# A change to a kernel

A Trainium2 kernel in raw Bass. Each change is traced through the code before it is run; then its result is given, and at the end why.

## The inputs

From the reference program:

~~~python
D_MODEL = 2048
BATCH = 1
SEQ = 256
DEPTH = 2
HEAD_DIM = 128
N_HEADS = D_MODEL // HEAD_DIM
D_MIX = N_HEADS * HEAD_DIM
FOX_HEADS = N_HEADS // 2
NSA_HEADS = N_HEADS - FOX_HEADS
NSA_KV_HEADS = 2
NSA_GROUP = NSA_HEADS // NSA_KV_HEADS
CMP_BLOCK = 32
CMP_STRIDE = 16
SEL_BLOCK = 64
SEL_TOPK = 16
WINDOW = 512
Q_BLOCK = 128
SEL_Q_CHUNK = 16
D_FF = 5632
CONV_WIDTH = 3
ROPE_THETA = 10000.0
FORGET_BIAS_INIT = 3.0
FORCE_BONUS = 1000.0
NEG_INF = -1e30
TINY = 1e-30
EPS = 1e-6
D_IN = 3 * FOX_HEADS * HEAD_DIM + FOX_HEADS + NSA_HEADS * HEAD_DIM + 6 * NSA_KV_HEADS * HEAD_DIM + 3 * NSA_HEADS
kernel_name = "hymba_fox_nsa_convffn_adaln"
_drawn_inputs = setup_inputs
def setup_inputs(seed: int = 0) -> dict:
    key = jax.random.key(seed)
    ks = jax.random.split(key, 20)
    f32 = jnp.float32
    nrm = lambda k, shape, sc: jax.random.normal(k, shape, f32) * sc
    L, D, HD = DEPTH, D_MODEL, HEAD_DIM
    return {
        "x": nrm(ks[0], (BATCH, SEQ, D), 1.0),
        "c": nrm(ks[1], (BATCH, D), 1.0),
        "attn_norm_g": 1.0 + nrm(ks[2], (L, D), 0.01),
        "ffn_norm_g": 1.0 + nrm(ks[3], (L, D), 0.01),
        "w_ada": nrm(ks[4], (L, D, 6 * D), 0.5 * D ** -0.5),
        "b_ada": nrm(ks[5], (L, 6 * D), 0.01),
        "w_in": nrm(ks[6], (L, D, D_IN), D ** -0.5),
        "b_fgate": FORGET_BIAS_INIT + nrm(ks[7], (L, FOX_HEADS), 0.5),
        "cmp_pos_k": nrm(ks[8], (L, CMP_BLOCK, HD), 0.02),
        "cmp_pos_v": nrm(ks[9], (L, CMP_BLOCK, HD), 0.02),
        "w_cmp1_k": nrm(ks[10], (L, CMP_BLOCK * HD, HD), (CMP_BLOCK * HD) ** -0.5),
        "w_cmp2_k": nrm(ks[11], (L, HD, HD), HD ** -0.5),
        "w_cmp1_v": nrm(ks[12], (L, CMP_BLOCK * HD, HD), (CMP_BLOCK * HD) ** -0.5),
        "w_cmp2_v": nrm(ks[13], (L, HD, HD), HD ** -0.5),
        "w_out": nrm(ks[14], (L, D_MIX, D), D_MIX ** -0.5),
        "w_up": nrm(ks[15], (L, D, 2 * D_FF), D ** -0.5),
        "conv_w": nrm(ks[16], (L, CONV_WIDTH, 2 * D_FF), CONV_WIDTH ** -0.5),
        "conv_b": nrm(ks[17], (L, 2 * D_FF), 0.01),
        "w_down": nrm(ks[18], (L, D_FF, D), D_FF ** -0.5),
        "final_norm_g": 1.0 + nrm(ks[19], (D,), 0.01),
    }
def setup_inputs(seed=0):
    import zlib
    import numpy as np
    out = dict(_drawn_inputs(seed))
    spreads = {}
    factors = {'attn_norm_g': 8.0,
     'ffn_norm_g': 8.0,
     'b_ada': 3.967,
     'cmp_pos_k': 8.0,
     'cmp_pos_v': 30.48,
     'conv_b': 8.0,
     'final_norm_g': 34.213}
    for name, (base, spread) in spreads.items():
        noise = np.random.default_rng([zlib.crc32(name.encode()), seed]).standard_normal(out[name].shape)
        drawn = base * np.exp(spread * noise) if base else spread * noise
        out[name] = __import__('jax').numpy.asarray(drawn.astype(out[name].dtype))
    for name, factor in factors.items():
        out[name] = (out[name] * factor).astype(out[name].dtype)
    return out
~~~

## The kernel

This version passes the check below. Parts that the changes do not touch are left out, as marked.

~~~python
from contextlib import ExitStack
import numpy as np
import concourse.bass as bass
from concourse import mybir
ALU = mybir.AluOpType
ACT = mybir.ActivationFunctionType
AX = mybir.AxisListType
F32 = mybir.dt.float32
F32R = mybir.dt.float32r
P = 128
D = 2048
T = 256
TB = T // P
KT = D // P
DEPTH = 2
HD = 128
FOX = 8
NSA = 8
KV = 2
GROUP = NSA // KV
FF = 5632
FT = FF // P
D_IN = 3 * FOX * HD + FOX + NSA * HD + 6 * KV * HD + 3 * NSA
NG0 = D_IN - 3 * NSA
FF0 = 3 * FOX * HD
CB, CS = 32, 16
NC = (T - CB) // CS + 1
SCALE = 1.0 / float(np.sqrt(HD))
ROOT = float(np.sqrt(HD))
EPS = 1e-6
NEG = -1e30
TINY = 1e-30
ZQ, ZK, ZV = 0, FOX, 2 * FOX
ZNQ = 3 * FOX
ZKC, ZVC, ZKS, ZVS, ZKW, ZVW = (ZNQ + NSA + KV * n for n in range(6))
ZT = ZNQ + NSA + 6 * KV
SLOTS = 4
ASLOTS = 4
HSLOTS = 2
BANKS = 4
CHUNKS = 6 * D // 512
PRE_CUTS = (1, 2, 3)
LEAD = 2
HIDDEN = (2, 4, 6, 7)
V_GA, V_GF = 0, KT
V_CW = 2 * KT
V_CB = V_CW + 2 * FT * 3
V_BF = V_CB + 2 * FT
V_L = V_BF + FOX
V_FIN = DEPTH * V_L
V_C = V_FIN + KT
V_BA = V_C + KT
V_N = V_BA + DEPTH * 6 * KT
M_SHA, M_SCA, M_GA, M_SHF, M_SCF, M_GF = (KT * n for n in range(6))
C_ID = 0
C_NEG = C_ID + P
C_TRI = C_NEG + P
C_COS = C_TRI + TB * T
C_SIN = C_COS + T
C_CNEG = C_SIN + T
C_C01 = C_CNEG + TB * 16
C_SEL = C_C01 + TB * 16
C_N = C_SEL + FOX
def constants():
# ... lines 65 to 69 left out
    for b in range(TB):
# ... lines 71 to 73 left out
        c[:, C_C01 + b * 16:C_C01 + b * 16 + NC] = seen
    half = HD // 2
    inv = np.float32(10000.0) ** (-np.arange(0, HD, 2, dtype=np.float32) / np.float32(HD))
    ang = (t.astype(np.float32)[:, None] * inv[None, :]).astype(np.float32).T
    c[:, C_COS:C_COS + T] = np.concatenate([np.cos(ang), np.cos(ang)])
    c[:half, C_SIN:C_SIN + T] = np.sin(ang)
    c[half:, C_SIN:C_SIN + T] = -np.sin(ang)
    for h in range(FOX):
        c[h, C_SEL + h] = 1.0
        c[32 + h, C_SEL + h] = 1.0
    return c
def tiles_of_ada(items):
    return sum({"A": 1, "P": 3}.get(x[0], 0) for x in items)
class Phase:
    def __init__(self, name, layer, iters, items, groups=0, ktiles=(), first_group=0, after=None, first_chunk=0):
        self.name, self.layer, self.iters, self.items = name, layer, iters, items
        self.groups, self.ktiles, self.first_group = groups, ktiles, first_group
        self.first_chunk = first_chunk
        self.after, self.hands_on = after, False
        if after:
            after.hands_on = True
        self.m_per = sum(x[0] == "M" for x in items)
        self.b_per = sum(x[0] == "A" for x in items)
        self.r_per = len(items) - self.b_per
        self.a_per = tiles_of_ada(items)
        self.chunks = self.b_per // KT + sum(x[0] == "P" for x in items) // (KT // 4)
def weave(groups, steps, adas=()):
    out, a = [], 0
    for n in range(groups * steps):
        out.append(("M", n // steps, n % steps))
        for _ in range(adas[n % len(adas)] if adas else 0):
            out.append(("A", a // KT, a % KT))
            a += 1
    return out
def plan():
    four = (4, 4, 4, 4)
    down = (4,) * 8 + (3,) * 4
    one = (2, 5, 5, 4)
    heads = (2, 6, 3, 5)
    half = (1, 2, 2, 2, 2, 3, 2, 2)
    ph, chunk = [], 0
    def add(name, layer, iters, items, **k):
        nonlocal chunk
        x = Phase(name, layer, iters, items, first_chunk=chunk, **k)
        chunk += x.chunks * iters
        ph.append(x)
        return x
    for l in range(DEPTH):
        if l == 0:
            add("pre", l, 4, [("P", c, r) for c in range(2) for r in range(KT // 4)])
        nsaa = add("nsaa", l, 3, weave(1, 4, () if l else one), groups=1, ktiles=four)
        items = weave(2, 4, () if l else one)
        for n in range(3, -1, -1):
            s = HIDDEN[n]
            at = items.index(("M", s // 4, s % 4)) + 1
            items.insert(at, ("W", 0, n))
        nsab = add("nsab", l, 1, items, groups=2, ktiles=four, first_group=3, after=nsaa)
        foxa = add("foxa", l, 1, weave(2, 4, half), groups=2, ktiles=four, after=nsab)
        add("foxb", l, 4, weave(1, 4, heads), groups=1, ktiles=four, first_group=2, after=foxa)
        add("outn", l, 2, weave(2, 2), groups=2, ktiles=(4, 4))
        add("outf", l, 2, weave(2, 2, () if l else (3, 5, 3, 5)), groups=2, ktiles=(4, 4))
        up = add("up", l, 11, weave(2, 4, () if l else (1, 2, 2, 3, 1, 2, 2, 3)), groups=2, ktiles=four)
        add("down", l, 4, weave(1, 12, (0, 1, 1, 2, 1, 2, 2, 2, 2, 2, 1, 0) if l
            else (1, 3, 3, 3, 3, 3, 2, 3, 3, 3, 3, 2)), groups=1, ktiles=down,
            after=up)
    assert chunk == DEPTH * CHUNKS
    s = m = a = b = g = r = 0
    kinds = []
    for x in ph:
        x.s0, x.m0, x.a0, x.b0, x.g0, x.r0 = s, m, a, b, g, r
        assert s % SLOTS == 0 and x.r_per % SLOTS == 0 and x.b_per % ASLOTS == 0
        assert m % HSLOTS == 0 and x.m_per % HSLOTS == 0
        kinds += [y[0] for y in x.items if y[0] != "A"] * x.iters
        s += x.r_per * x.iters
        r += BANKS * x.iters * x.groups * (x.name in ("outf", "down"))
        m += x.m_per * x.iters
        a += x.a_per * x.iters
        b += x.b_per * x.iters
        g += x.groups * x.iters
    return ph, kinds
def repeat(eng, start, end, body):
    if end - start == 1:
        body(start)
    elif end > start:
        with eng.Fori(start, end) as i:
            body(i)
class Chain:
    def __init__(self, eng, sem):
        self.eng, self.sem, self.base, self.k, self.i, self.per = eng, sem, 0, 0, None, 0
    def __call__(self, ins):
        ins.then_inc(self.sem, 1)
        self.k += 1
        at = self.base + self.k if self.i is None else self.i * self.per + (self.base + self.k)
        self.eng.wait_ge(self.sem, at)
    def loop(self, start, end, per, body):
        self.base, self.k = self.base + self.k, 0
        def one(i):
            self.i, self.per, self.k = i, per, 0
            self.base -= start * per
            body(i)
            self.base += start * per
            assert self.k == per, (self.k, per)
        repeat(self.eng, start, end, one)
        self.i, self.k = None, 0
        self.base += per * (end - start)
def trunk(nc, xT, par, pos, consts, w_ada, w_in, w_cmp1_k, w_cmp1_v, w_cmp2_k, w_cmp2_v,
# ... lines 180 to 188 left out
    def phase(name, l):
        return next(x for x in phases if x.name == name and x.layer == l)
    with ExitStack() as ctx:
        at = [(nc.sbuf_base + 31) // 32 * 32]
        def place(name, shape, dt=F32, offset=None):
            size = int(np.prod(shape[1:])) * 4
            if offset is None:
                offset = at[0]
                at[0] += (size + 31) // 32 * 32
            return nc.alloc_sbuf_tensor_at(name, shape, dt, offset=offset)
        def end_of(offset, shape):
            return offset + (int(np.prod(shape[1:])) * 4 + 31) // 32 * 32
# ... lines 201 to 226 left out
        def inside(name, shape, dt=F32):
            t = place(name, shape, dt, offset=cur[0])
            cur[0] = end_of(cur[0], shape)
            assert cur[0] <= arena_end, name
            return t
# ... lines 232 to 275 left out
        ps = ctx.enter_context(nc.psum_tensor("ps", [P, 8, 512], F32))
        sem = {}
        def S(name):
            if name not in sem:
                sem[name] = ctx.enter_context(nc.semaphore(name))
            return sem[name]
# ... lines 282 to 287 left out
        hi_ready, lo_ready = S("hi_ready"), S("lo_ready")
        ada_sum, mod_ready = S("ada_sum"), S("mod_ready")
        bank_full, half_out, bank_free = S("bank_full"), S("half_out"), S("bank_free")
        conv_y, conv_done, silu_done, prod_done, acthi, act_ready = (
# ... lines 292 to 310 left out
        def modc(l, tile):
            return mod[:, l * 6 * KT + tile:l * 6 * KT + tile + 1]
        def flat(tile):
            return tile.rearrange("p o t -> p (o t)")
        def rows(w, k0, kn):
            return w[k0 * P:(k0 + kn) * P, :].rearrange("(k p) n -> p k n", p=P)
        def tiles_out(x, i=None):
            n = x.iters if i is None else i
            return n * (4 * x.groups) + (BANKS + 4 * x.g0)
        def n_of(l, n):
            return (NSA + FOX) * l + n
        block = ctx.enter_context(nc.Block())
        @block.sync
        def _(sp):
            def slot_wait(s, i, x):
                if s < SLOTS:
                    return
                who, counts = {"M": (w_used, nm), "W": (w1_used, nw), "P": (pre_used, na)}[kinds[s - SLOTS]]
                c1 = counts[s - SLOTS + 1]
                if isinstance(i, int):
                    sp.wait_ge(who, c1)
                else:
                    c2 = counts[s - SLOTS + x.r_per + 1]
                    sp.wait_ge(who, (i - 1) * (c2 - c1) + c1)
            def source(x, i, item):
# ... lines 336 to 340 left out
                if kind == "P":
                    return rows(w_ada, 4 * q, 4)[:, :, bass.ds(i * 1024 + g * 512, 512)]
                k0, kn = sum(x.ktiles[:q]), x.ktiles[q]
                if x.name in ("foxa", "foxb"):
                    return rows(w_in[l], k0, kn)[:, :, bass.ds(i * (512 * x.groups) + (x.first_group + g) * 512, 512)]
                if x.name in ("nsaa", "nsab"):
                    return rows(w_in[l], k0, kn)[:, :, bass.ds(i * 512 + ((x.first_group + g) * 512 + FF0 + FOX), 512)]
                if x.name in ("outn", "outf"):
                    return rows(w_out[l], k0 + (FOX if x.name == "outn" else 0), kn)[
                        :, :, bass.ds(i * (512 * x.groups) + g * 512, 512)]
# ... lines 351 to 388 left out
        EXT = 6 * 16
        def ring_pos(x, posn):
            return sum(y[0] != "A" for y in x.items[:posn])
        def arrived(eng, x, i, posn):
            per, n = x.r_per // SLOTS, ring_pos(x, posn)
            eng.wait_ge(full[n % SLOTS], i * (32 * per) + 32 * (x.s0 // SLOTS + n // SLOTS + 1))
        def k_end(x, q):
            return sum(x.ktiles[:q + 1])
        def early_steps(x):
            if x.name not in ("nsaa", "outn", "outf", "up"):
                return []
            return [n for n, y in enumerate(x.items) if y[0] == "M"][:HSLOTS]
        def following(x):
            name, l = {"foxb": ("outn", x.layer), "outn": ("outf", x.layer), "outf": ("up", x.layer),
                       "down": ("nsaa", x.layer + 1)}.get(x.name, (None, 0))
            return phase(name, l) if name and l < DEPTH else None
        def ada_place(x, c):
            return (6, acc2) if x.name == "pre" and c == 1 else (7, acc)
        def m_pos(x, posn):
            return sum(y[0] == "M" for y in x.items[:posn])
        def m_index(x, i, posn):
            return i * x.m_per + (x.m0 + sum(y[0] == "M" for y in x.items[:posn]))
        def a_index(x, i, posn):
            return i * x.a_per + (x.a0 + tiles_of_ada(x.items[:posn]))
        @block.tensor
        def _(pe):
            pe.wait_ge(ones_ready, 1)
            pe.wait_ge(cact_ready, 1)
            def main_step(x, i, posn):
# ... lines 418 to 421 left out
                if x.name == "outn":
                    pe.wait_ge(o_done, n_of(x.layer, NSA - 1 + q))
                elif x.name == "outf":
                    pe.wait_ge(o_done, n_of(x.layer, NSA + k_end(x, q)))
                if x.name in ("nsaa", "up"):
                    pe.wait_ge(h_ready, 4 * (2 * x.layer + (x.name == "up")) + q + 1)
                if x.name == "down":
                    pe.wait_ge(act_ready, 1 + FT // 2 * x.layer + (sum(x.ktiles[:q + 1]) + 1) // 2)
                first, last = q == 0, q == len(x.ktiles) - 1
                k0, kn = sum(x.ktiles[:q]), x.ktiles[q]
                rhs = {"down": actb, "outn": ob}.get(x.name, hb)
                for b in range(BANKS):
# ... lines 434 to 444 left out
            def ada_total(x, i, posn, start=True):
                pe.wait_ge(ada_used, a_index(x, i, posn))
                if x.name == "foxa" and m_pos(x, posn) > 3:
                    pe.wait_ge(vsw_ready, x.layer + 1)
                elif x.name == "foxb" and not (isinstance(i, int) and i == 0):
# ... lines 450 to 457 left out
            def ada_half(x, i, posn):
# ... lines 459 to 461 left out
                if r == 0:
                    if not (isinstance(i, int) and i == 0):
                        pe.wait_ge(mod_ready, i * x.chunks + (c - 1))
                    pe.matmul(ps[:, bank, 0:4], ones[:], zeros[:], start=True, stop=False)
                for b in range(4):
# ... lines 467 to 471 left out
            def chunk_ends(x, posn):
                for n in range(posn + 1, len(x.items)):
                    if x.items[n][0] == "M":
                        return None
                    if x.items[n][0] == "A" and x.items[n][2] == KT - 1:
                        return n + 1
                return None
# ... lines 479 to 502 left out
            def norm(n):
                if n:
                    pe.wait_ge(sq_added, BANKS + KT * n)
                else:
                    pe.wait_ge(ss_ready, 1)
                pe.matmul(ps[:, 5, 0:T], ones[:], ssum[:], start=True, stop=True).then_inc(ssb_ready, 1)
            ident = c_sb[:, C_ID:C_ID + P]
            neg = c_sb[:, C_NEG:C_NEG + P]
            def prelude(l, step):
                if step == 0:
                    pe.wait_ge(xlo_ready, l + 1)
                    for k in range(KT):
                        pe.matmul(ps[0:32, 5, :], wxhi[:, k, :], hb[:, k, :], start=k == 0, stop=False)
                        mm = pe.matmul(ps[0:32, 5, T:2 * T], wxlo[:, k, :], hb[:, k, 0:T], start=False, stop=k == KT - 1)
                    mm.then_inc(ext_sum, 1)
                elif step == 2:
                    pe.wait_ge(esum_ready, l + 1)
                    for tb in range(TB):
                        mm = pe.transpose(ps[:, 5, tb * 32:tb * 32 + 32], esum[0:32, tb * P:(tb + 1) * P],
                                          c_sb[0:32, C_ID:C_ID + 32])
                    mm.then_inc(ext_t, 1)
                if step in HIDDEN:
                    n = HIDDEN.index(step)
                    kind, half = n // 2, n % 2
                    if step == HIDDEN[2]:
                        compressed(l, 0)
                    x = phase("nsab", l)
                    posn = x.items.index(("W", 0, n))
                    pe.wait_ge(xb_ready, 2 * l + kind + 1)
                    arrived(pe, x, 0, posn)
                    for j in range(16):
                        w = raw[:, ring_pos(x, posn) % SLOTS].rearrange("p k (j n) -> p (k j) n", n=P)[:, j, :]
                        mm = pe.matmul(ps[:, 4, 0:KV * NC], w, xb[:, kind, half * 16 + j, :],
                                       start=half == 0 and j == 0, stop=half == 1 and j == 15)
                    mm.then_inc(w1_used, 1)
                if step == 6:
                    pe.wait_ge(lf_ready, l + 1)
                    for tb in range(TB):
                        mm = pe.matmul(ps[0:FOX, 5, P:P + T], lf[:, tb, :],
                                       c_sb[:, C_TRI + tb * T:C_TRI + (tb + 1) * T],
                                       start=tb == 0, stop=tb == TB - 1)
                    mm.then_inc(cum_ready, 1)
                if step == 9:
                    compressed(l, 1)
                if step == 10:
                    pe.wait_ge(bank_free, tiles_out(phase("nsab", l)))
                    pe.wait_ge(cmpc_ready, 2 * l + 2)
                    pe.wait_ge(mod_ready, phase("foxa", l).first_chunk + phase("foxa", l).chunks - 1)
                    for n, tile in enumerate((ZVS, ZVW)):
                        for g in range(KV):
                            for tb in range(TB):
                                dst = ps[:, 6 + n, (g * TB + tb) * P:(g * TB + tb + 1) * P]
                                mm = pe.transpose(dst, z[:, tile + g, tb * P:(tb + 1) * P], ident)
                    mm.then_inc(vsw_t, 1)
            def compressed(l, kind):
                pe.wait_ge(gel_ready, 2 * l + kind + 1)
                if kind == 0:
                    mm = pe.matmul(ps[:, 6, 0:KV * NC], w2[:, 0, :], gel[:], start=True, stop=True)
                else:
                    pe.wait_ge(cmpc_ready, 2 * l + 1)
                    for g in range(KV):
                        mm = pe.matmul(ps[0:NC, 6, g * P:(g + 1) * P], gel[:, g * NC:(g + 1) * NC],
                                       w2[:, 1, :], start=True, stop=True)
                mm.then_inc(cmp_ready, 1)
            def scores(bank, q, keys, n, left=None, right=None):
                for m, (tb, kb) in enumerate(((0, 0), (1, 0), (1, 1))):
                    dst = ps[:, bank, m * P:(m + 1) * P]
                    diag = tb == kb
                    mm = pe.matmul(dst, q[:, tb * P:(tb + 1) * P], keys[:, kb * P:(kb + 1) * P],
                                   start=True, stop=not (left is not None or diag))
                    if left is not None:
                        mm = pe.matmul(dst, left[0:40, tb * P:(tb + 1) * P], right[0:40, kb * P:(kb + 1) * P],
                                       start=False, stop=not diag)
                    if diag:
                        mm = pe.matmul(dst, ident, neg, start=False, stop=True)
                return mm
            def nsa_scores(l, i, j):
                n = i * 2 + j
                if j == 0 and isinstance(i, int):
                    pe.wait_ge(cmpc_ready, 2 * l + 2)
                    pe.wait_ge(vsw_ready, l + 1)
                    pe.wait_ge(bias_ready, l + 1)
                else:
                    pe.wait_ge(p_ready, n + n_of(l, 0))
                pe.wait_ge(stage_ready, n + (NSA * l + 1))
                for tb in range(TB):
                    pe.matmul(ps[:, 5, T + P + tb * 16:T + P + tb * 16 + NC], qn[:, j, tb * P:(tb + 1) * P],
                              kcT[:, j * NC:(j + 1) * NC], start=True, stop=True)
                scores(5, qn[:, j], z[:, ZKS + j, :], n)
                scores(6, qn[:, j], z[:, ZKW + j, :], n).then_inc(s_ready, 1)
            def turn_cs(l, i, j):
                n = i * 2 + j
                pe.wait_ge(pn_ready, n + n_of(l, 1))
                if l or not (isinstance(n, int) and n == 0):
                    pe.wait_ge(ptc_ready, n * 2 + 24 * l)
                for tb in range(TB):
                    pe.transpose(ps[:, 4, tb * P:(tb + 1) * P], prc[:, tb, :], ident)
                for m in range(2):
                    mm = pe.transpose(ps[:, 4, (m + 2) * P:(m + 3) * P], pr[:, j, 0, m * P:(m + 1) * P], ident)
                mm.then_inc(pt_ready, 1)
            def turn_sw(l, i, j):
                pe.wait_ge(ptc_ready, (i * 2 + j) * 2 + (24 * l + 1))
                pe.transpose(ps[:, 4, 0:P], pr[:, j, 0, 2 * P:3 * P], ident)
                for m in range(3):
                    mm = pe.transpose(ps[:, 4, (m + 1) * P:(m + 2) * P], pr[:, j, 1, m * P:(m + 1) * P], ident)
                mm.then_inc(pt_ready, 1)
            def nsa_values(l, i, j):
# ... lines 610 to 614 left out
                if j == 0:
                    pe.wait_ge(mod_ready, i * x.chunks + (x.first_chunk + x.chunks))
                pe.matmul(ps[:, 7, 0:T], vc[0:NC, j, :], ptc[0:NC, :], start=True, stop=False)
                for u in range(2):
# ... lines 619 to 638 left out
            def fox_scores(l, h):
                pe.wait_ge(r_ready, FOX * l + h + 1)
                pe.wait_ge(p_ready, n_of(l, NSA + max(h - 1, 0)))
                pe.transpose(ps[:, 5 + h % 2, 3 * P:4 * P], z[:, ZV + h, 0:P], ident)
                scores(5 + h % 2, z[:, ZQ + h, :], z[:, ZK + h, :], h, Lb, Rb[:, h % 2, :]).then_inc(s_ready, 1)
            def fox_turn(l, h):
                pe.wait_ge(pn_ready, n_of(l, NSA + h + 1))
                pe.wait_ge(ptc_ready, 24 * l + 2 * NSA + h)
                pe.transpose(ps[:, 4, 0:P], z[:, ZV + h, P:T], ident)
                for m in range(3):
                    mm = pe.transpose(ps[:, 4, (m + 1) * P:(m + 2) * P], pr[:, h % 2, 0, m * P:(m + 1) * P], ident)
                mm.then_inc(pt_ready, 1)
            def fox_values(l, h):
                pe.wait_ge(ptc_ready, 24 * l + 2 * NSA + h + 1)
                pe.wait_ge(o_done, n_of(l, NSA + h))
                t = pt[:, h % 2]
                pe.matmul(ps[:, 7, 0:P], vf0[:, h % 4, :], t[:, 0:P], start=True, stop=True)
                pe.matmul(ps[:, 7, P:T], vf0[:, h % 4, :], t[:, P:T], start=True, stop=False)
                pe.matmul(ps[:, 7, P:T], vf1[:, h % 2, :], t[:, T:3 * P], start=False, stop=True).then_inc(pv_ready, 1)
            def fox_heads(l, step):
                for lag, part in ((3, fox_values), (2, fox_turn), (0, fox_scores)):
                    if 0 <= step - lag < FOX:
                        part(l, step - lag)
            for l in range(DEPTH):
# ... lines 663 to 666 left out
                run(phase("nsaa", l))
                run(phase("nsab", l), lambda i, step: prelude(l, step))
                run(phase("foxa", l), lambda i, step: prelude(l, 8 + step))
                run(phase("foxb", l), lambda i, step: nsa_heads(l, i, step))
                last = GROUP - 1
# ... lines 672 to 677 left out
                run(phase("outn", l), lambda i, step: fox_heads(l, 4 * i + step + LEAD))
                run(phase("outf", l), lambda i, step: fox_heads(l, FOX + LEAD) if i == 0 and step == 0 else None)
                norm(2 * l + 1)
                run(phase("up", l))
# ... lines 682 to 684 left out
        def _(act):
# ... lines 686 to 688 left out
            def split_hi(x, i, posn):
                slot, m = ring_pos(x, posn) % SLOTS, m_pos(x, posn)
                kn = x.ktiles[x.items[posn][2]]
                arrived(act, x, i, posn)
                if not (isinstance(i, int) and i == 0 and x.m0 + m < HSLOTS):
                    act.wait_ge(w_used, i * x.m_per + (x.m0 + m - HSLOTS + 1))
                act.activation(whi[:, m % HSLOTS, 0:kn, :], raw[:, slot, 0:kn, :], ACT.Copy)\
                   .then_inc(hi_ready, 1)
            def early(x):
                for posn in early_steps(x):
                    split_hi(x, 0, posn)
            def full_bank(x, i, g, b):
                if b < BANKS - 1:
                    act.wait_ge(bank_full, i * (3 * x.groups) + (3 * (x.g0 + g) + b + 1))
                else:
                    act.wait_ge(w_used, i * x.m_per + (x.m0 + (g + 1) * (x.m_per // x.groups)))
            def out_plain(x, i, g, stage):
                squares = x.name in ("outf", "down")
                if stage == 0:
                    for b in range(BANKS):
# ... lines 709 to 719 left out
            def conv_col(l, tile, n):
                return par_sb[:, bass.ds(tile * 3 + (l * V_L + V_CW + n), 1)]
            def out_conv(x, i, g, stage):
                l = x.layer
                G = i * x.groups + g
# ... lines 725 to 745 left out
            def evac(x, i, g, stage):
                (out_conv if x.name == "up" else out_plain)(x, i, g, stage)
            def run(x, beside=None):
                def body(i, first):
                    for posn, item in enumerate(x.items):
                        if item[0] == "M":
# ... lines 752 to 758 left out
                            elif q < 4 and not first:
                                evac(x, i - 1, x.groups - 1, q)
                            elif q < 4 and x.after:
                                evac(x.after, x.after.iters - 1, x.after.groups - 1, q)
                            if beside and x.name != "outn":
                                beside(i, m_pos(x, posn))
# ... lines 765 to 824 left out
            def stage(l, i, j):
                act.activation(qn[:, j, :], flat(z[:, bass.ds(i + (ZNQ + GROUP * j), 1), :]), ACT.Copy)\
                   .then_inc(stage_ready, 1)
            def nsa_exp(l, i, j):
                act.wait_ge(nb_ready, i * 2 + n_of(l, j + 1))
                act.activation(sc[:, :, 0:NC], sc[:, :, 0:NC], ACT.Exp, scale=SCALE)
                for u in (1, 2):
                    act.activation(pr[:, j, u - 1, 0:P], ps[:, 4 + u, 0:P], ACT.Exp, bias=nb[:, u, 0:1],
                                   scale=SCALE, accum_out=rs[:, u, 0:1])
                    a = act.activation(pr[:, j, u - 1, P:3 * P], ps[:, 4 + u, P:3 * P], ACT.Exp, bias=nb[:, u, 1:2],
                                       scale=SCALE, accum_out=rs[:, u, 1:2])
                a.then_inc(p_ready, 1)
            def copy_cs(l, i, j):
                act.wait_ge(pt_ready, i * 4 + (24 * l + 2 * j + 1))
                act.activation(ptc[:], ps[:, 4, 0:TB * P], ACT.Copy)
                act.activation(pt[:, 0, 0:T], ps[:, 4, T:2 * T], ACT.Copy).then_inc(ptc_ready, 1)
            def copy_sw(l, i, j):
                act.wait_ge(pt_ready, i * 4 + (24 * l + 2 * j + 2))
                act.activation(pt[:].rearrange("p u n -> p (u n)")[:, T:6 * P], ps[:, 4, :], ACT.Copy)\
                   .then_inc(ptc_ready, 1)
            def nsa_high(l, i, j):
                act.wait_ge(pv_ready, i * 2 + n_of(l, j + 1))
                act.activation(flat(ob[:, bass.ds(i + GROUP * j, 1), 0:T]), ps[:, 7, 0:T], ACT.Copy)\
                   .then_inc(ohi_ready, 1)
# ... lines 849 to 871 left out
            def fox_exp(l, h):
                act.wait_ge(nb_ready, n_of(l, NSA + h + 1))
                p, bank = h % 2, 5 + h % 2
                act.activation(vf0[:, h % 4, :], ps[:, bank, 3 * P:4 * P], ACT.Copy)
                act.activation(pr[:, p, 0, 0:P], ps[:, bank, 0:P], ACT.Exp, bias=nb[:, 1, 0:1],
                               scale=SCALE, accum_out=rs[:, 1, 0:1])
                act.activation(pr[:, p, 0, P:3 * P], ps[:, bank, P:3 * P], ACT.Exp, bias=nb[:, 1, 1:2],
                               scale=SCALE, accum_out=rs[:, 1, 1:2]).then_inc(p_ready, 1)
            def fox_copy(l, h):
                act.wait_ge(pt_ready, 24 * l + 2 * NSA + h + 1)
                act.activation(vf1[:, h % 2, :], ps[:, 4, 0:P], ACT.Copy)
                act.activation(pt[:, h % 2, :], ps[:, 4, P:4 * P], ACT.Copy).then_inc(ptc_ready, 1)
            def fox_high(l, h):
                act.wait_ge(pv_ready, n_of(l, NSA + h + 1))
                act.activation(hb[:, h, 0:T], ps[:, 7, 0:T], ACT.Copy).then_inc(ohi_ready, 1)
            def fox_heads(l, step):
                for lag, part in ((4, fox_copy), (2, fox_exp), (5, fox_high)):
                    if 0 <= step - lag < FOX:
                        part(l, step - lag)
            for l in range(DEPTH):
                norm(2 * l)
                run(phase("nsaa", l))
                run(phase("nsab", l), lambda i, step: prelude(l, step))
                run(phase("foxa", l), lambda i, step: prelude(l, 8 + step))
                run(phase("foxb", l), lambda i, step: nsa_heads(l, i, step))
                nsa_heads(l, GROUP, 1)
# ... lines 898 to 901 left out
                fox_heads(l, FOX + LEAD + 1)
                split_hi(phase("outf", l), 0, 1)
                fox_heads(l, FOX + LEAD + 2)
                run(phase("outf", l))
                split_hi(phase("up", l), 0, 1)
                norm(2 * l + 1)
# ... lines 908 to 913 left out
        def _(dve):
# ... lines 915 to 922 left out
            def split_lo(x, i, posn):
                kn = x.ktiles[x.items[posn][2]]
                slot, high = ring_pos(x, posn) % SLOTS, m_pos(x, posn) % HSLOTS
                dve.wait_ge(hi_ready, m_index(x, i, posn) + 1)
                dve.tensor_tensor(wlo[:, slot, 0:kn, :], raw[:, slot, 0:kn, :],
                                  whi[:, high, 0:kn, :].bitcast(F32), ALU.subtract).then_inc(lo_ready, 1)
            def early(x):
                for posn in early_steps(x):
                    split_lo(x, 0, posn)
            def ada_step(x, i, posn):
# ... lines 933 to 942 left out
                for n, (k, tile) in enumerate(tiles):
# ... lines 944 to 946 left out
                    else:
                        dve.wait_ge(ada_used, a_index(x, i, posn) + n)
                        a = dve.scalar_tensor_tensor(out=sums[:], in0=tile, scalar=c, in1=sums[:],
                                                     op0=ALU.mult, op1=ALU.add)
                    a.then_inc(ada_used, 1)
            def ada_out(x, i, c):
                first = x.first_chunk + c
                dve.wait_ge(ada_sum, i * x.chunks + (first + 1))
                col = i * (4 * x.chunks) + first * 4
                bank, _ = ada_place(x, c)
                dve.tensor_tensor(mod[:, bass.ds(col, 4)], ps[:, bank, 0:4],
                                  par_sb[:, bass.ds(col + V_BA, 4)], ALU.add).then_inc(mod_ready, 1)
                dve.wait_ge(mod_ready, i * x.chunks + (first + 1))
            def out_plain(x, i, g, stage):
                l = x.layer
                if stage == 0:
                    for b in range(BANKS):
                        n = i * (4 * x.groups) + (4 * (x.g0 + g) + b + 1)
                        dve.wait_ge(half_out, n)
                        tile = i * (4 * x.groups) + (4 * (x.first_group + g) + b)
                        if x.name in ("nsaa", "nsab", "foxa", "foxb"):
                            at_ = tile + (ZNQ if x.name in ("nsaa", "nsab") else 0)
                            dve.tensor_tensor(flat(z[:, bass.ds(at_, 1), :]), ps[:, b, 0:T], evb[:, b, :], ALU.add)\
                               .then_inc(bank_free, 1)
                        else:
                            own(dve.tensor_tensor(evb[:, b, :], ps[:, b, 0:T], evb[:, b, :], ALU.add))
                            gate_ = mod[:, bass.ds(tile + (6 * KT * l + (M_GF if x.name == "down" else M_GA)), 1)]
                            xt = flat(x_sb[:, bass.ds(tile, 1), :])
                            dve.scalar_tensor_tensor(out=xt, in0=evb[:, b, :], scalar=gate_, in1=xt,
                                                     op0=ALU.mult, op1=ALU.add).then_inc(bank_free, 1)
                elif stage == 1 and x.name in ("outf", "down"):
                    for b in range(BANKS):
                        n = i * (BANKS * x.groups) + (x.r0 + BANKS * g + b + 1)
                        dve.wait_ge(sq_ready, n)
                        dve.wait_ge(sq_added, n + (BANKS - 1))
                        dve.tensor_tensor(ssum[:], ssum[:], evb[:, b, :], ALU.add).then_inc(sq_added, 1)
            def conv_col(l, tile, n):
                return par_sb[:, bass.ds(tile * 3 + (l * V_L + V_CW + n), 1)]
            def out_conv(x, i, g, stage):
                l = x.layer
                G = i * x.groups + g
                n0 = l * (FT // 2)
                if stage == 0:
                    for b in range(BANKS):
                        n = i * (4 * x.groups) + (4 * (x.g0 + g) + b + 1)
                        dve.wait_ge(half_out, n)
                        u = ub[:, b, 2:T + 2]
                        dve.tensor_tensor(u, ps[:, b, 0:T], u, ALU.add).then_inc(bank_free, 1)
                elif stage == 1:
                    for tap in (1, 0):
                        for b in range(BANKS):
# ... lines 998 to 1000 left out
                            a = dve.scalar_tensor_tensor(out=yb[:, b, :], in0=ub[:, b, tap:T + tap],
                                                         scalar=conv_col(l, tile, tap), in1=yb[:, b, :],
                                                         op0=ALU.mult, op1=ALU.add)
                            if tap == 1:
                                if b == BANKS - 1:
# ... lines 1006 to 1016 left out
            def evac(x, i, g, stage):
                (out_conv if x.name == "up" else out_plain)(x, i, g, stage)
            def run(x, beside=None, waits=0):
                ends_late = x.m_per and x.chunks and x.items[-1][0] == "A"
                def body(i, first):
                    pending = None if first or not ends_late else (x, i - 1, x.chunks - 1)
                    if first and late:
                        pending = late.pop()
                    step = None
                    for posn, item in enumerate(x.items):
                        if item[0] == "M":
# ... lines 1028 to 1037 left out
                            elif q < 4 and not first:
                                evac(x, i - 1, x.groups - 1, q)
                            elif q < 4 and x.after:
                                evac(x.after, x.after.iters - 1, x.after.groups - 1, q)
                            if first and g == 0 and q == len(x.ktiles) - 1 and x.name in ("outf", "down"):
                                own(dve.memset(ssum[:], 0.0))
                            if pending:
# ... lines 1045 to 1068 left out
                body(0, True)
                per = waits + (BANKS * x.groups if x.name in ("outn", "outf", "down") else 0)
                per += x.groups * (x.name == "up")
                own.loop(1, x.iters, per, lambda i: body(i, False))
                if ends_late:
                    late.append((x, x.iters - 1, x.chunks - 1))
                if following(x):
                    split_lo(following(x), 0, 0)
# ... lines 1077 to 1083 left out
            def flush():
                if late:
                    ada_out(*late.pop())
            def norm(n):
                final = n == 2 * DEPTH
                if n == 0:
                    def part(step):
                        if step == 0:
                            dve.wait_ge(xsq_ready, 1)
                            dve.tensor_reduce(ssum[:], nrm[:].rearrange("p k t -> p t k"), AX.X, ALU.add)\
                               .then_inc(ss_ready, 1)
                        elif step == 1:
# ... lines 1096 to 1119 left out
            def root(n):
                dve.wait_ge(ssb_ready, n + 1)
                dve.tensor_scalar(var[:], ps[:, 5, 0:T], 1.0 / D, EPS, ALU.mult, ALU.add).then_inc(var_ready, 1)
                dve.wait_ge(root_ready, n + 1)
                own(dve.reciprocal(rstd[:], rstd[:]))
            def normed(n, q):
                dve.tensor_tensor(nrm[:, 4 * q:4 * q + 4, :], x_sb[:, 4 * q:4 * q + 4, :],
                                  rstd[:].unsqueeze(1).broadcast_to([P, 4, T]), ALU.mult).then_inc(t_ready, 1)
            def column_scale(n):
                if n == 2 * DEPTH:
                    return
                l = n // 2
                gain = V_GF if n % 2 else V_GA
                scl = M_SCF if n % 2 else M_SCA
                dve.scalar_tensor_tensor(out=acol[:], in0=mod[:, l * 6 * KT + scl:l * 6 * KT + scl + KT], scalar=1.0,
                                         in1=par_sb[:, l * V_L + gain:l * V_L + gain + KT],
                                         op0=ALU.add, op1=ALU.mult).then_inc(acol_ready, 1)
            def low(n, q):
                dve.wait_ge(hhi_ready, 4 * n + q + 1)
                hi = hb[:, 4 * q:4 * q + 4, 0:T].bitcast(F32)
                dve.tensor_tensor(hb[:, 4 * q:4 * q + 4, T:2 * T], nrm[:, 4 * q:4 * q + 4, :], hi, ALU.subtract)\
                   .then_inc(h_ready, 1)
            def rope(t0, n):
                zz = z[:, t0:t0 + n, :]
                half = HD // 2
                for a, b in ((0, half), (half, 0)):
                    sin = c_sb[b:b + half, C_SIN:C_SIN + T].unsqueeze(1).broadcast_to([half, n, T])
                    last = dve.tensor_tensor(rtmp[a:a + half, 0:n, :], z[b:b + half, t0:t0 + n, :], sin, ALU.mult)
                    own(last)
                cos = c_sb[:, C_COS:C_COS + T].unsqueeze(1).broadcast_to([P, n, T])
                own(dve.tensor_tensor(zz, zz, cos, ALU.mult))
                own(dve.tensor_tensor(zz, zz, rtmp[:, 0:n, :], ALU.add))
            def blocks(kind, l):
                for g in range(KV):
                    tile = z[:, (ZVC if kind else ZKC) + g, :]
                    for half in range(2):
                        src = tile[:, half * 16:half * 16 + NC * CS].rearrange("p (n j) -> p j n", j=CS)
                        ps_ = pos_sb[:, kind, half * 16:half * 16 + 16].unsqueeze(2).broadcast_to([P, 16, NC])
                        a = dve.tensor_tensor(xb[:, kind, half * 16:half * 16 + 16, g * NC:(g + 1) * NC], src, ps_, ALU.add)
                a.then_inc(xb_ready, 1)
            cneg = c_sb[:, C_CNEG:C_CNEG + 32].rearrange("p (t n) -> p t n", t=TB)[:, :, 0:NC]
            c01 = c_sb[:, C_C01:C_C01 + 32].rearrange("p (t n) -> p t n", t=TB)[:, :, 0:NC]
            def prelude(l, step, after):
                if after:
                    return
# ... lines 1165 to 1172 left out
                elif step == 2:
                    dve.wait_ge(ehalf_ready, l + 1)
                    dve.tensor_tensor(esum[0:32, :], ps[0:32, 5, 0:T], esum[0:32, :], ALU.add).then_inc(esum_ready, 1)
                elif step == 4:
                    dve.wait_ge(ext_t, l + 1)
# ... lines 1178 to 1200 left out
                elif step == 10:
                    dve.wait_ge(bank_free, tiles_out(phase("nsab", l)))
                    rope(ZKS, KV)
                elif step == 11:
# ... lines 1205 to 1212 left out
            def nsa_top(l, i, j):
                dve.wait_ge(s_ready, i * 2 + n_of(l, j + 1))
                s = ps[:, 5, T + P:T + P + 32].rearrange("p (t n) -> p t n", t=TB)[:, :, 0:NC]
                own(dve.tensor_tensor(sc[:, :, 0:NC], s, cneg, ALU.add))
                dve.tensor_reduce(mx[:, 0, :], sc[:, :, 0:NC], AX.X, ALU.max)
                for u in (1, 2):
                    dve.tensor_reduce(mx[:, u, 0:1], ps[:, 4 + u, 0:P], AX.X, ALU.max)
                    a = dve.tensor_reduce(mx[:, u, 1:2], ps[:, 4 + u, P:3 * P], AX.X, ALU.max)
                own(a)
                for tb in range(TB):
                    dve.tensor_scalar(sc[:, tb, 0:NC], sc[:, tb, 0:NC], mx[:, 0, tb:tb + 1], None, ALU.subtract)
                dve.tensor_scalar(nb[:, 1:3, :], mx[:, 1:3, :], -SCALE, None, ALU.mult).then_inc(nb_ready, 1)
# ... lines 1225 to 1240 left out
            def nsa_low(l, i, j):
                dve.wait_ge(ohi_ready, i * 2 + n_of(l, j + 1))
                tile = bass.ds(i + GROUP * j, 1)
                dve.tensor_tensor(flat(ob[:, tile, T:2 * T]), ps[:, 7, 0:T], flat(ob[:, tile, 0:T]).bitcast(F32),
                                  ALU.subtract).then_inc(o_done, 1)
            def nsa_heads(l, i, step, after):
                later = not (isinstance(i, int) and i == 0)
                there = not (isinstance(i, int) and i == GROUP)
                part = nsa_scale if after else nsa_top
                if step == 0 and later:
                    part(l, i - 1, 1)
                elif step == 2 and there:
                    part(l, i, 0)
                elif step in (1, 3) and after and later:
                    nsa_low(l, i - 1, step // 2)
            def fox_right(l, h):
                if h > 1:
                    dve.wait_ge(s_ready, n_of(l, NSA + h - 1))
                dve.tensor_scalar(Rb[0:40, h % 2, :], Rall[0:40, :], c_sb[0:40, C_SEL + h:C_SEL + h + 1], None, ALU.mult)\
                   .then_inc(r_ready, 1)
            def fox_top(l, h):
                dve.wait_ge(s_ready, n_of(l, NSA + h + 1))
                bank = 5 + h % 2
                dve.tensor_reduce(mx[:, 1, 0:1], ps[:, bank, 0:P], AX.X, ALU.max)
                own(dve.tensor_reduce(mx[:, 1, 1:2], ps[:, bank, P:3 * P], AX.X, ALU.max))
                dve.tensor_scalar(nb[:, 1, :], mx[:, 1, :], -SCALE, None, ALU.mult).then_inc(nb_ready, 1)
            def fox_scale(l, h):
                dve.wait_ge(p_ready, n_of(l, NSA + h + 1))
                own(dve.tensor_scalar(rr[:, 1, :], rs[:, 1, :], TINY, None, ALU.max))
                own(dve.reciprocal(rr[:, 1, :], rr[:, 1, :]))
                for tb in range(TB):
                    cols = pr[:, h % 2, 0, 0:P] if tb == 0 else pr[:, h % 2, 0, P:3 * P]
                    a = dve.tensor_scalar(cols, cols, rr[:, 1, tb:tb + 1], None, ALU.mult)
                a.then_inc(pn_ready, 1)
            def fox_low(l, h):
                dve.wait_ge(ohi_ready, n_of(l, NSA + h + 1))
                dve.tensor_tensor(hb[:, h, T:2 * T], ps[:, 7, 0:T], hb[:, h, 0:T].bitcast(F32), ALU.subtract)\
                   .then_inc(o_done, 1)
            def fox_heads(l, step, after):
                for lag, part in ((2, fox_scale), (5, fox_low)) if after else ((0, fox_right), (2, fox_top)):
                    if 0 <= step - lag < FOX:
                        part(l, step - lag)
            for l in range(DEPTH):
# ... lines 1284 to 1299 left out
                run(phase("outf", l))
                dve.wait_ge(bank_free, tiles_out(phase("outf", l)))
                dve.sem_inc(x_done, 1)
                norm(2 * l + 1)
# ... lines 1304 to 1310 left out
        def _(pool):
            own = Chain(pool, pool_own)
            def load_ada(x):
                def one(i, n):
                    c = x.first_chunk + n // KT
                    if not (isinstance(i, int) and x.b0 + i * x.b_per + n < ASLOTS):
                        pool.wait_ge(ada_used, i * x.a_per + (x.a0 + n - ASLOTS + 1))
                    k = n % KT
                    pool.dma_start(ada_raw[:, n % ASLOTS, :],
                                   w_ada[k * P:(k + 1) * P, bass.ds(i * (512 * x.chunks) + c * 512, 512)])\
                        .then_inc(ada_full[n % ASLOTS], 16)
                def body(i):
                    for n in range(x.b_per):
                        one(i, n)
# ... lines 1325 to 1327 left out
            def loads(l, *names):
                for name in names:
                    load_ada(phase(name, l))
# ... lines 1331 to 1338 left out
_OUT = (P, KT, T)
def kernel(**inputs):
# ... lines 1341 to 1345 left out
    def cols(a, *tail):
        a = a.reshape((a.shape[0], -1, P) + tail)
        return _np.moveaxis(a, 2, 0)
    def per_layer(a):
        return a.reshape(P, DEPTH, -1)
# ... lines 1351 to 1371 left out
    args = [nc.dram_tensor(k, v.shape, _mybir.dt.from_np(v.dtype), kind="ExternalInput").ap()
            for k, v in arrays.items()]
    args.append(nc.dram_tensor("out_T", _OUT, _mybir.dt.float32, kind="ExternalOutput").ap())
# ... lines 1375 to 1379 left out
~~~

## The check

Each version is built for the chip and then run in the instruction-level simulator with its race detector on. The run must end, and the outputs must be finite and agree with the reference within bounds. A version can fail by a data race, a semaphore race, a deadlock, NaN or inf, wrong values, a read of memory that it has not written, or a refusal by the build. The simulator fills memory that was never written with NaN and refuses most reads of bytes that still belong to an earlier tile.

## Change 1, to the kernel above

~~~diff
--- before.py
+++ after.py
@@ -128,10 +128,10 @@
             at = items.index(("M", s // 4, s % 4)) + 1
             items.insert(at, ("W", 0, n))
         nsab = add("nsab", l, 1, items, groups=2, ktiles=four, first_group=3, after=nsaa)
-        foxa = add("foxa", l, 1, weave(2, 4, half), groups=2, ktiles=four, after=nsab)
+        foxa = add("foxa", l, 1, weave(2, 4, half if l else one), groups=2, ktiles=four, after=nsab)
         add("foxb", l, 4, weave(1, 4, heads), groups=1, ktiles=four, first_group=2, after=foxa)
         add("outn", l, 2, weave(2, 2), groups=2, ktiles=(4, 4))
-        add("outf", l, 2, weave(2, 2, () if l else (3, 5, 3, 5)), groups=2, ktiles=(4, 4))
+        add("outf", l, 1, weave(4, 2, () if l else (1, 3)), groups=4, ktiles=(4, 4))
         up = add("up", l, 11, weave(2, 4, () if l else (1, 2, 2, 3, 1, 2, 2, 3)), groups=2, ktiles=four)
         add("down", l, 4, weave(1, 12, (0, 1, 1, 2, 1, 2, 2, 2, 2, 2, 1, 0) if l
             else (1, 3, 3, 3, 3, 3, 2, 3, 3, 3, 3, 2)), groups=1, ktiles=down,
~~~

### Trace

1. The hunk has two edits.
 - `foxa` in layer 0 takes its ada weave from `one` = (2,5,5,4) in place of `half`; layer 1 keeps `half`. Touched: `x.chunks`, `first_chunk`, the A positions, `ada_raw` slots, `ada_used`, `ada_sum`, `mod_ready`, PSUM bank 7.
 - `outf` becomes one trip of four groups instead of two trips of two, with adas (1,3) in layer 0. Touched: banks 0..3, ring slots, `bank_free`, `sq_added`, `ssum`.

2. Does the chunk total still meet `assert chunk == DEPTH * CHUNKS`, which is 48?
 - Layer 0 before: pre 4·2=8, nsaa 3, nsab 2 (32 A over 8 steps), foxa 1, foxb 4, outf 2, up 11, down 4·2=8, giving 39. Layer 1: foxa 1, foxb 4, down 4, giving 9. Sum 48.
 - After: foxa has 8 steps of `one` = 32 A, so `b_per // KT` = 2. outf has 8 steps of (1,3) = 16 A, so 1 chunk in one trip. The sum is again 48, and the assert holds.

3. Are layer 0's modulation columns ready in time? `norm(1)` uses M_SHF and M_SCF, tiles 48..79, hence chunks 12..19. Through outf the count is 8+3+2+2+4+1 = 20, as before. M_GA is chunks 8..11, all produced by nsab. This closes.

4. Plan asserts: foxa has b_per 32 and r_per 8; outf has r_per 8, m_per 8, b_per 16. All pass `% SLOTS`, `% ASLOTS` and `% HSLOTS`. `r0` adds 4·1·4 = 16, formerly 4·2·2 = 16.

5. outf addressing: `bass.ds(i * (512 * x.groups) + g * 512, 512)` with i=0 and g=0..3 gives columns 0, 512, 1024, 1536, the same four. The DVE tile `i * (4 * x.groups) + (4 * (x.first_group + g) + b)` gives 0..15. Squares wait at r0+4g+b+1, running 1..16. `own.loop(1, 1, ...)` runs nothing, and `Chain` folds `k` into `base` there, so its count stays right. The `ssum` memset keeps its guard `first and g == 0`. No printed line of outf breaks.

6. foxa's chunks now: pre, nsaa and nsab make 13, so `first_chunk` = 13 and `chunks` = 2. The A items follow the M items thus: M0 2, M1 5 (7), M2 5 (12), M3 4 (16), then the same for M4..M7. The first chunk (index 13) therefore ends after M3 and the second (index 14) after M7. With `half`, the only chunk ended after M7.

7. Which waits use `chunks`? The PE's prelude at step 10, reached through `prelude(l, 8 + step)` at foxa step 2, has `pe.wait_ge(mod_ready, phase("foxa", l).first_chunk + phase("foxa", l).chunks - 1)`. Before: 13+1-1 = 13, satisfied by nsab's last chunk. After: 13+2-1 = 14, which is foxa's own first chunk. Only after that wait does the PE transpose ZVS and ZVW into banks 6 and 7 and increment `vsw_t`.

8. Who brings `mod_ready` to 14? `ada_out` waits `ada_sum, i * x.chunks + (first + 1)` = 14 before its add. So the PE must have run the total of chunk 13. Its last A tile stands after M3, while the step-10 wait belongs to step 2. PE `run` is left out, so whether its order might put that total ahead of step 10 must be tested separately.

9. Could an early total rescue it? `ada_total` first waits for `ada_used` at `a_index(x, i, posn)`; then `if x.name == "foxa" and m_pos(x, posn) > 3: pe.wait_ge(vsw_ready, x.layer + 1)`. `chunk_ends` returns the position just after the A with r = 15; there M0..M3 precede, so m_pos = 4 and the wait is taken, for value 1. `vsw_ready` reports the evacuation of the vsw transposes; its increment is in left-out lines, but its data come from `vsw_t`, issued only at step 10.

10. Both orders fail. Step 10 first: the PE blocks for `mod_ready` 14, with the total still behind it in its own stream. Total first: the PE blocks for `vsw_ready` 1, with the transposes behind it. The Trainium skill's architecture overview gives each engine its own instruction stream, synchronised only by semaphores, so a wait on work later in the same stream cannot be met. Layer 1 keeps one chunk and would be free of this, but is never reached.

11. Weighing: outf appears sound on its printed lines; the foxa cycle holds on every schedule in layer 0, before any output. PE `run` is left out and `ada_total` partly hidden, yet the printed waits suffice. The forecast is a deadlock on the tensor engine in foxa of layer 0.

Verdict before the run: it deadlocks (chance of passing: 4 in 100).

### Result

The version deadlocked.

~~~text
DeadlockException: Deadlock detected!
simulate(): machine quiescent with 49 timeline(s) still parked — deadlock:
  core 0 I-10790: parked on SemWait { wait: SyncWait { sync_type: semaphore, id: 123, ant_name: Some("half_out"), wait_mode: sem_ge_imm, wait_value: Some(21), wait_reg: None }, receive_overhead_ns: 7 }
  core 0 I-14979: parked on SemWait { wait: SyncWait { sync_type: semaphore, id: 116, ant_name: Some("ada_used"), wait_mode: sem_ge_imm, wait_value: Some(193), wait_reg: None }, receive_overhead_ns: 8 }
  core 0 I-2318: parked on SemWait { wait: SyncWait { sync_type: semaphore, id: 121, ant_name: Some("mod_ready"), wait_mode: sem_ge_imm, wait_value: Some(14), wait_reg: None }, receive_overhead_ns: 29 }
[cut]
~~~

## Trying a fix

Steps 7 to 10 found this fault: `mod_ready` 14 is the prelude's wait, while `ada_used` 193 and `half_out` 21 are held up behind it. The transposes need only the chunks before `foxa` finished, 13 in layer 0, so the wait must count `first_chunk` alone.

~~~diff
--- before.py
+++ after.py
@@ -548,5 +548,5 @@
                     pe.wait_ge(bank_free, tiles_out(phase("nsab", l)))
                     pe.wait_ge(cmpc_ready, 2 * l + 2)
-                    pe.wait_ge(mod_ready, phase("foxa", l).first_chunk + phase("foxa", l).chunks - 1)
+                    pe.wait_ge(mod_ready, phase("foxa", l).first_chunk)
                     for n, tile in enumerate((ZVS, ZVW)):
                         for g in range(KV):
~~~

The wait falls to 13 in layer 0 and keeps its value in layer 1. Bank 7 is then free of the earlier chunk, and the first total of `foxa` follows the transposes and waits for `vsw_ready`. The risk is the left-out producer of `vsw_ready`: if it stands behind `ada_out` of chunk 13 on the vector engine, a second cycle appears. An engine that copies without waiting for that chunk makes a pass more likely than not. Chance of passing: 70 in 100.

The patched version passed the check.

The run confirms that waiting for `first_chunk` ends the deadlock, and that the feared second cycle behind the left-out producer of `vsw_ready` does not arise; the patched version was not run on a chip. The patch cures the fault, drops no order that bank 7 needs and keeps both edits of the change. Another place to try is foxa's weave, with its first chunk ending well before M2; whether that is enough rests on the left-out lines of `run`, and no run tested it.

## Why change 1 failed

The deciding rule comes from the code: step 10 writes bank 7 and needs only the preceding chunk's read of that bank, which nsab's last chunk supplies in layer 0 and the last chunk of layer 0's `down` supplies in layer 1. Before the change `chunks - 1` was zero in both layers, and that protected the line. The `vsw_ready` wait still keeps the later total behind the transposes. A chip would hang too: the Trainium skill's page on debugging hangs names unsatisfiable semaphore waits as a cause (not run).

The trace in hindsight. Steps 6 to 10 decided it. Step 3 is false in "all produced by nsab": nsaa's three trips make chunks 8, 9 and 10, and nsab makes 11 and 12; the readiness conclusion survives. Step 5's "running 1..16" holds for layer 0; in layer 1 `r0` is 32, giving 33..48.

Steps 8 to 10 allowed for the left-out `run` and partly hidden `ada_total` by trying both orders. `half_out` stuck short of 21 points to step 10 blocking first, before foxa's group 0 finished. The patched version keeps the four-group outf, which settles step 11's doubt about it for the check.

To carry over. When a phase's chunk count changes, recheck every wait value built from `chunks`: a term such as `chunks - 1` may now demand a chunk that the same engine only produces later in its own stream.
